# A change to a kernel

A Trainium2 kernel in raw Bass. Each change is traced through the code before it is run; then its result is given, and at the end why.

## The inputs

From the reference program:

~~~python
D_MODEL = 1024
BATCH = 1
SEQ = 256
DEPTH = 1
DEC_BATCH = 8
DEC_SEQ = 4
PAST_LEN = 2048
PAGE_SIZE = 128
N_META = 16
EPS = 1e-6
NEG_INF = -1e30
A_HEADS = 8
A_KV_HEADS = 2
A_HEAD_DIM = 64
A_GROUP = A_HEADS // A_KV_HEADS
WINDOW = 128
ATTN_BLOCK = 128
ROPE_THETA = 500000.0
ROPE_DIM = A_HEAD_DIM // 4
META_PAD = ATTN_BLOCK - N_META
B_HEADS = 4
B_KEY_DIM = 64
B_VAL_DIM = 128
GATE_RANK = 16
GATE_NORMALIZER = 16.0
GLA_CHUNK = 64
PEER_HEADS = 8
PEER_KEYS = 128
PEER_EXPERTS = PEER_KEYS * PEER_KEYS
PEER_QDIM = 128
PEER_HALF = PEER_QDIM // 2
PEER_TOPK = 16
PEER_BLOCK = 256
A_Q_WIDTH = A_HEADS * A_HEAD_DIM
A_KV_WIDTH = A_KV_HEADS * A_HEAD_DIM
B_QK_WIDTH = B_HEADS * B_KEY_DIM
B_V_WIDTH = B_HEADS * B_VAL_DIM
PROJ_SIZES = (A_Q_WIDTH, A_KV_WIDTH, A_KV_WIDTH, B_QK_WIDTH, B_QK_WIDTH, B_V_WIDTH, B_V_WIDTH, GATE_RANK, D_MODEL, D_MODEL)
PROJ_COLS = sum(PROJ_SIZES)
kernel_name = 'hybrid_swa_gla_peer_step'
_drawn_inputs = setup_inputs
def setup_inputs(seed: int = 0) -> dict:
    key = jax.random.key(seed)
    ks = jax.random.split(key, 21)
    def nrm(k, shape, scale):
        return jax.random.normal(k, shape, jnp.float32) * scale
    return {
        'x_prompt': nrm(ks[0], (BATCH, SEQ, D_MODEL), 1.0),
        'x_sample': nrm(ks[1], (DEC_BATCH, DEC_SEQ, D_MODEL), 1.0),
        'cache_k_window': nrm(ks[2], (DEPTH, DEC_BATCH, WINDOW, A_KV_HEADS, A_HEAD_DIM), 1.0),
        'cache_v_window': nrm(ks[3], (DEPTH, DEC_BATCH, WINDOW, A_KV_HEADS, A_HEAD_DIM), 1.0),
        'state_gla': nrm(ks[4], (DEPTH, DEC_BATCH, B_HEADS, B_KEY_DIM, B_VAL_DIM), 0.5),
        'meta_tokens': nrm(ks[5], (N_META, D_MODEL), 1.0),
        'g_norm_mix': 1.0 + nrm(ks[6], (DEPTH, D_MODEL), 0.05),
        'w_in': nrm(ks[7], (DEPTH, D_MODEL, PROJ_COLS), D_MODEL ** -0.5),
        'w_gate_up': nrm(ks[8], (DEPTH, GATE_RANK, B_QK_WIDTH), GATE_RANK ** -0.5),
        'b_gate': nrm(ks[9], (DEPTH, B_QK_WIDTH), 0.1),
        'attn_sinks': nrm(ks[10], (DEPTH, A_HEADS), 0.5),
        'g_gla_norm': 1.0 + nrm(ks[11], (DEPTH, B_VAL_DIM), 0.05),
        'w_branch_a': nrm(ks[12], (DEPTH, A_Q_WIDTH, D_MODEL), A_Q_WIDTH ** -0.5),
        'w_branch_b': nrm(ks[13], (DEPTH, B_V_WIDTH, D_MODEL), B_V_WIDTH ** -0.5),
        'w_out': nrm(ks[14], (DEPTH, D_MODEL, D_MODEL), D_MODEL ** -0.5),
        'g_norm_ffn': 1.0 + nrm(ks[15], (DEPTH, D_MODEL), 0.05),
        'w_peer_q': nrm(ks[16], (DEPTH, D_MODEL, PEER_HEADS * PEER_QDIM), D_MODEL ** -0.5),
        'peer_sub_keys': nrm(ks[17], (DEPTH, PEER_HEADS, 2, PEER_KEYS, PEER_HALF), PEER_HALF ** -0.5),
        'peer_u': nrm(ks[18], (DEPTH, PEER_EXPERTS, D_MODEL), D_MODEL ** -0.5),
        'peer_v': nrm(ks[19], (DEPTH, PEER_EXPERTS, D_MODEL), PEER_HEADS ** -0.5),
        'g_norm_final': 1.0 + nrm(ks[20], (D_MODEL,), 0.05),
    }
def setup_inputs(seed=0):
    import zlib
    import numpy as np
    out = dict(_drawn_inputs(seed))
    spreads = {}
    factors = {'attn_sinks': 8.0}
    for name, (base, spread) in spreads.items():
        noise = np.random.default_rng([zlib.crc32(name.encode()), seed]).standard_normal(out[name].shape)
        drawn = base * np.exp(spread * noise) if base else spread * noise
        out[name] = __import__('jax').numpy.asarray(drawn.astype(out[name].dtype))
    for name, factor in factors.items():
        out[name] = (out[name] * factor).astype(out[name].dtype)
    return out
~~~

## The kernel

This version passes the check below. Parts that the changes do not touch are left out, as marked.

~~~python
from contextlib import ExitStack
import numpy as np
import concourse.bass as bass
from concourse import mybir
F32 = mybir.dt.float32
F32R = mybir.dt.float32r
I32 = mybir.dt.int32
U32 = mybir.dt.uint32
ALU = mybir.AluOpType
ACT = mybir.ActivationFunctionType
AX_X = mybir.AxisListType.X
P = 128
D = 1024
KT = D // P
SEQ, META, DEC_B, DEC_T = 256, 16, 8, 4
SAMP = DEC_B * DEC_T
PAST, META_PAD, WINDOW = 2048, 112, 128
AH, AKV, AD = 8, 2, 64
# ... lines 19 to 22 left out
CHUNK = 64
RANK = 16
PH, PK, TOPK = 8, 128, 16
# ... lines 26 to 30 left out
A, B, C = 0, 1, 2
COL = (0, 128, 256)
# ... lines 33 to 37 left out
TILES = (A, B, C)
ORDER = (C, A, B)
# ... lines 40 to 43 left out
CST_AT, _n = {}, 0
for _name, _w in CST.items():
    CST_AT[_name] = (_n, _w)
    _n += _w
CST_COLS = _n
E8_COLS = 8 * P
def shape_constants():
# ... lines 51 to 66 left out
    step = q % DEC_T
    for grp in range(2):
        key = np.arange(160)[None]
        new = (key - 128) // DEC_T == grp * 4 + q // 32
        new = new & ((key - 128) % DEC_T <= step)
        c["mask_s"][:, grp * 160:grp * 160 + 160] = np.where(np.where(key < 128, key >= step, new), 0.0, NEG)
# ... lines 73 to 92 left out
def psum_jobs():
    jobs = [("gvecT", "v")]
    jobs += [(f"hT{t}.{half}", "v") for t in (A, B) for half in range(2)] + [("kv0", "a")]
# ... lines 96 to 118 left out
AT = {name: i for i, (name, _) in enumerate(JOBS)}
DRAINS = {k: [n for n, e in JOBS if e == k] for k in "vax"}
ORDINAL = {n: i + 1 for e in "vax" for i, n in enumerate(DRAINS[e])}
DRAINER = dict(JOBS)
RING = 3
UNITS = [("kv", 0, None), ("q", 1, None), ("vb", 2, None), ("gb", 0, "kv2"), ("qkb", 1, "qc3"), ("ga0", 2, "vbT3"),
         ("ga1", 0, "gb3"), ("gr0", 1, "qb1"), ("gr1", 2, "ga3"), ("wa", 3, "pvB"), ("wb", 4, "pvB"), ("wo0", 0, "ga7"),
         ("wo1", 5, "o2"), ("wq0", 6, "o1"), ("wq1", 0, "woC"), ("wo0b", 2, "gr7"), ("wo1b", 3, "za7")]
SLOT_OF = {n: s for n, s, _ in UNITS}
NS = 8
GROUPS = 32
# ... lines 130 to 138 stand in the diff
    return (8, 9, 0, 1, 2, 3)[(q - EARLY) % 6] if q < WIDER else (4, 5, 6, 7, 8, 9, 0, 1, 2, 3)[(q - WIDER) % NB]
USES = [sum(slot_of(p) == slot_of(q) for p in range(q + 1)) for q in range(NQ)]
BEFORE = [max((p for p in range(q) if slot_of(p) == slot_of(q)), default=None) for q in range(NQ)]
def pick_of(q):
    i = q % GROUPS
    if q // GROUPS == 0:
        return i // 8 + 4 * (i % 8 // 2), i % 2
    if q // GROUPS == 1:
        return i % 16, i // 16
    return i // 2, i % 2
SHARED = [(8, 1)[q // GROUPS] if q < 2 * GROUPS else 2 for q in range(NQ)]
# ... lines 150 to 157 stand in the diff
def half_of(k):
# ... lines 159 to 166 stand in the diff
    i, every = q - route_at(n), 1 if n == 2 else 2
    return (i // every,) if 0 <= i < 14 * every and i % every == 0 else ()
def list_at(n):
    return route_at(n) + (14 if n == 2 else 27)
WORK = []
MERGES = [f"z{_s}{_m}" for _s in "ab" for _m in range(KT)]
MERGE_AT = (-1, -1, 0, 1, 2, 3, 3, 4, 5, 6, 7, 7, 8, 9, 10, 10)
for _i, _z in enumerate(MERGES):
# ... lines 175 to 191 stand in the diff
WORK_ORDINAL = {n: i + 1 for e in "va" for i, n in enumerate(WORK_DRAINS[e])}
def pieces_of(job, last):
    if job == "pq1":
# ... lines 195 to 201 stand in the diff
def work_until(e, q):
    return [w[0] for w in WORK if w[1] == e and w[3] == q]
def hybrid_step(nc, x_prompt, x_sample, cache_k, cache_v, state_gla, meta_tokens, g_mix, w_in, w_gate_up, b_gate,
                sinks, g_gla, w_a, w_b, w_out, g_ffn, w_pq, sub_keys, peer_uv, g_final, cst_in,
                y_prompt, y_sample, nk_prompt, nv_prompt, ns_prompt, nk_sample, nv_sample, ns_sample):
    with ExitStack() as ctx:
# ... lines 208 to 216 left out
        def sem(name):
            return ctx.enter_context(nc.semaphore(name))
        ps = ctx.enter_context(nc.psum_tensor("ps", [P, 8, 512], F32))
        (cst, x, hT, gvec, gT, stat, xqc, gq, gfq, cstat, fst, keys), at = place(
            SB_BASE, ("cst", [P, CST_COLS]), ("x", [P, 2, D]), ("hT", [P, KT, NT]), ("gvec", [19, P]), ("gT", [P, 19]),
            ("stat", [P, 4, 4]), ("xqc", [P, 256]), ("gq", [P, 256]), ("gfq", [P, 256]),
# ... lines 223 to 226 left out
        (yaT, ybT, mT, ring), room_at = place(at, ("yaT", [P, AG, NO]), ("ybT", [P, BH, NO]), ("mT", [P, KT, AB]),
# ... lines 228 to 255 left out
        (mq, mTc), _ = place(marks["mq"], ("mq", [P, 256]), ("mTc", [P, KT, SAMP]))
# ... lines 257 to 261 left out
        (sgb,), _ = place(marks["gate"], ("sgb", [P, KT, AB]))
# ... lines 263 to 270 left out
        (e8, cand, pick, lists, idx, wT), at = place(
            at, ("e8", [P, 8, P], F32R), ("cand", [P, 2, TOPK * TOPK]), ("pick", [P, 2, TOPK, TOPK]),
            ("lists", [P, 4, 8, TOPK]), ("idx", [P, N_UNITS, GROUPS], I32), ("wT", [P, N_UNITS, GROUPS]))
# ... lines 274 to 279 left out
        (htc,), _ = place(marks["mq"], ("htc", [P, KT, SAMP]))
        (h2q,), _ = place(marks["eb"], ("h2q", [P, 256]))
        tslots = [nc.alloc_sbuf_tensor_at(f"tslot{i}", [P, 4096], F32, offset=t) for i, t in enumerate(t_at)]
# ... lines 283 to 288 left out
        (h2, hla), _ = place(t_at[1], ("h2", [P, 2, D]), ("hla", [P, 2, D], F32R))
# ... lines 290 to 295 left out
        xq = (h2[:, 0, :].rearrange("p (q e) -> p q e", q=4), h2[:, 1, :].rearrange("p (q e) -> p q e", q=4),
              xqc[:, :].rearrange("p (q e) -> p q e", q=1))
# ... lines 298 to 314 left out
        y_out = [sem(f"y_out{i}") for i in range(len(FINALS))]
# ... lines 316 to 350 left out
        def take(eng, job):
            eng.wait_ge(filled, AT[job] + 1)
            return ps[:, AT[job] % 8, :]
# ... lines 354 to 358 left out
        def work_bank(job):
            return ps[:, WORK[WORK_AT[job]][4], :]
# ... lines 361 to 363 left out
        def work_release(ins, job):
            ins.then_inc(work_drained[WORK[WORK_AT[job]][1]], 1)
        def work_need(eng, job):
            eng.wait_ge(work_drained[WORK[WORK_AT[job]][1]], WORK_ORDINAL[job])
# ... lines 368 to 395 left out
        def _(sp):
# ... lines 397 to 401 left out
            sp.dma_start(x[:, B, :], x_prompt[0, 128:256, :]).then_inc(x_in[B], 16)
            sp.dma_start(xc[0:SAMP, :], x_sample.rearrange("b t d -> (b t) d")).then_inc(x_in[C], 16)
            sp.dma_start(xc[SAMP:SAMP + META, :], meta_tokens).then_inc(x_in[C], 16)
            for unit, i, last in UNITS:
                if last in WORK_AT:
                    sp.wait_ge(work_filled, WORK_AT[last] + 1)
                elif last:
                    sp.wait_ge(filled, AT[last] + 1)
# ... lines 410 to 413 left out
                if unit == "ga0":
                    sp.wait_ge(roped, 3)
                    need(sp, "kv0", "kv1", "kv2")
                    for c0, prompt, sample in ((512, nk_prompt, nk_sample), (640, nv_prompt, nv_sample)):
                        sp.dma_start(prompt[0, 0].rearrange("s g d -> s (g d)"),
                                     qkv[:, B, c0:c0 + P]).then_inc(mixer_out, 16)
                        sp.dma_start(sample[0, :, WINDOW - DEC_T:WINDOW].rearrange("b t g d -> b t (g d)"),
                                     qkv[0:SAMP, C, c0:c0 + P]).then_inc(mixer_out, 16)
# ... lines 422 to 445 left out
            for i, (t, parts) in enumerate(FINALS):
                sp.wait_ge(y_ready, i + 1)
                n, p0 = len(parts), parts[0]
# ... lines 449 to 458 left out
        def _(pool):
# ... lines 460 to 496 left out
            def gather(q):
# ... lines 498 to 511 left out
                if q == EARLY + 1:
                    pool.wait_ge(merged, KT)
# ... lines 514 to 525 left out
        def _(pe):
# ... lines 527 to 551 left out
            def turn_normed(t):
                pe.wait_ge(rows_normed, t + 1)
                r = ROWS[t]
                for half in range(2):
                    bank = open_(f"hT{t}.{half}").rearrange("p (k r) -> p k r", k=4)
                    for k in range(4):
                        c0 = (4 * half + k) * P
# ... lines 559 to 620 left out
            def quarters_of(unit, job, rows):
# ... lines 622 to 624 left out
                for k in range(KT):
                    for c in range(4):
                        c0 = (c % 2) * 256
# ... lines 628 to 657 left out
            def attend(t):
# ... lines 659 to 670 left out
                for i, second in enumerate((A, C if t == A else B)):
                    n = P if i == 0 else ROWS[second]
                    for g in range(AKV):
                        c0 = 640 + g * AD
                        ins = pe.matmul(bank[g * AD:g * AD + AD, :], qkv[0:n, second, c0:c0 + AD],
# ... lines 676 to 693 left out
            quarters_of("ga", "cga", hT[:, :, 256:NO])
            attend(A)
            scores(B)
# ... lines 697 to 702 left out
            for grp in range(2):
# ... lines 704 to 708 left out
                close(pe.matmul(bank[:, 0:P], pnT[:, grp, :], qkv[0:SAMP, C, 640:768], start=False, stop=True))
# ... lines 710 to 714 left out
            attend(B)
            for t in ORDER:
                bank, r = open_(f"keT{t}").rearrange("p (c d) -> p c d", c=4), ROWS[t]
                need(pe, "kb1")
                for p in range(2):
                    ins = pe.transpose(bank[0:r, p, :], ket[:, p, COL[t]:COL[t] + r], ident)
                close(ins)
            for t in ORDER:
# ... lines 723 to 725 left out
                for h in range(BH):
                    ins = pe.matmul(bank[0:r, h * r:h * r + r], kt[:, h // 2, COL[t]:COL[t] + r],
                                    qh[:, h, COL[t]:COL[t] + r], start=True, stop=True)
                close(ins)
            first_gate(5)
            chunks = [(C, SAMP, META), (A, 0, CHUNK), (A, CHUNK, CHUNK), (B, 0, CHUNK), (B, CHUNK, CHUNK)]
            need(pe, "keT1", "vb2")
            for n, (t, r0, r) in enumerate(chunks):
# ... lines 734 to 743 left out
            for h in range(BH):
                lanes = slice(SAMP * h, SAMP * h + SAMP)
                pe.matmul(bank[lanes, 0:BV], ats[:, h, :], vb[0:SAMP, C, h * BV:h * BV + BV], start=True, stop=False)
# ... lines 747 to 752 left out
            quarters_of("gr", "cgr", hT[:, :, 256:NO])
# ... lines 754 to 759 left out
            def sample_update(p):
                pe.wait_ge(decayed, 1)
                pe.wait_ge(vblk_ready, 2 * p + 2)
                for i in range(2):
                    bank = open_(f"us{p}.{i}")
                    for hh in range(2):
                        lanes, rows = slice(BK * hh, BK * hh + BK), slice(64 * hh, 64 * hh + SAMP)
                        ins = pe.matmul(bank[lanes, :], ke[rows, C, p, lanes], vblks[hh][:, 4 * i:4 * i + 4, :],
                                        start=True, stop=True)
                    close(ins)
            def read_states(t):
# ... lines 771 to 773 left out
                for h in range(BH):
                    cols = slice(h * BV, h * BV + BV)
                    pe.matmul(bank[:, cols], atm[:, t, h, :], vb[:, t, cols], start=True, stop=False)
                    for c in range(2):
                        r0 = c * CHUNK
                        ins = pe.matmul(bank[r0:r0 + CHUNK, cols], qh[:, h, COL[t] + r0:COL[t] + r0 + CHUNK],
# ... lines 780 to 793 left out
            read_states(B)
# ... lines 795 to 801 left out
            turn_read(B)
# ... lines 803 to 825 left out
            for half in range(2):
# ... lines 827 to 829 left out
                for b in range(2):
                    c0 = 256 * b + PK * half
                    for c in range(4):
                        ins = pe.matmul(bank[32 * c:32 * c + 32, c0:c0 + PK], qpc[lanes, b, 32 * c:32 * c + 32],
# ... lines 834 to 842 left out
                    ins = pe.matmul(bank[:, 16 * k:16 * k + 16], lists[:, k].rearrange("p i k -> p (i k)"), C_("gcol"),
                                    start=True, stop=True)
                return ins
            def spread_half(bank, w):
                pe.wait_ge(routed, 2 + w)
                for i in range(2):
# ... lines 849 to 855 stand in the diff
                if t == B:
# ... lines 857 to 867 stand in the diff
                if part == 0:
                    unit_ready(pe, "wq0")
                work_need(pe, f"tA{part}")
                for k in (2 * part, 2 * part + 1):
                    for hh in range(2):
                        ins = pe.matmul(bank[:, hh * P:hh * P + P], w[:, k, hh * P:hh * P + P],
                                        hT[:, k, COL[A]:COL[A] + P], start=(k == 0 and hh == 0), stop=True,
                                        skip_group_check=True)
                return ins
            def head_scores(bank, n):
                h0 = 2 * ((n - 1) % 4)
                for half in range(2):
# ... lines 880 to 882 left out
                    for hh in range(2):
                        k0 = 256 * hh + PK * half
                        ins = pe.matmul(bank[:, k0:k0 + PK], qp[lanes, hh, :], keysT[lanes, h0 + hh, :],
# ... lines 886 to 894 left out
            def spread_rows(k):
                q = SPREADS[k]
                t, g = TILE_OF[q // GROUPS], pick_of(q)[0]
                rows, v = (hlc[:, :], g % 4) if t == C else (hl[t][:, g // 8, :], g % 8)
                if q in (0, GROUPS, 5 * GROUPS):
                    pe.wait_ge(h2_split, ORDER.index(t) + 1)
                if 0 < q < GROUPS:
                    pe.wait_ge(dotted, q)
                elif k >= 2:
                    pe.wait_ge(dotted, SPREADS[k - 1])
                if q == GROUPS:
                    last_drained((2, 3), q - 2)
                for n in range(2):
                    cols = slice(512 * n, 512 * n + 512)
                    ins = pe.matmul(ps[:, half_of(k) + n, :], e8[:, v, :], rows[:, cols], start=True, stop=True)
                ins.then_inc(spread, 1)
            def last_drained(banks, q):
                for b in banks:
                    work_need(pe, [w[0] for w in WORK if w[2] < q and w[4] == b][-1])
            def combine(q):
                u, s = q // GROUPS, slot_of(q)
# ... lines 916 to 929 stand in the diff
                                    start=opens, stop=True, skip_group_check=True)
                ins.then_inc(combined, 1)
            def out_quarter(out, t, i, part):
                unit = f"wo{i // 2}b"
                unit_ready(pe, unit)
                w = slot(unit, KT)
                for k in range(4 * part, 4 * part + 4):
                    c0 = i % 2 * 256
                    ins = pe.matmul(out[:, 0:256], mT[:, k, COL[t]:COL[t] + P], w[:, k, c0:c0 + 256],
                                    start=(k == 0), stop=(k == KT - 1))
                return ins
            def turn_rows(out, t, half):
                pe.wait_ge(rows_normed, 4 + t)
                bank = out.rearrange("p (k r) -> p k r", k=4)
                for k in range(4):
                    c0 = (4 * half + k) * P
                    ins = pe.transpose(bank[:, k, :], h2[:, t, c0:c0 + P], ident)
                return ins
            def turn_quarter(out, i):
                work_need(pe, f"wA{i}")
                for m in range(2):
                    c0 = 256 * i + m * P
                    ins = pe.transpose(out[:, m * P:m * P + P], x[:, A, c0:c0 + P], ident)
                return ins
            def work(job, part):
                i, bank = WORK_AT[job], WORK[WORK_AT[job]][4]
                for earlier in WORK[i - 1::-1] if i and part == 0 else ():
                    if earlier[4] == bank:
                        work_need(pe, earlier[0])
                        break
                out, n = work_bank(job), int(job[-1])
                if job.startswith("za"):
                    ins = branch(out[:, 0:AB], "wa", n, yaT)
                elif job.startswith("zb"):
                    ins = branch(out[:, 0:AB], "wb", n, ybT)
                elif job[0:2] in ("wA", "wB"):
                    pe.wait_ge(merged, KT)
                    ins = out_quarter(out, "AB".index(job[1]), n, part)
                elif job[0:2] == "tA":
                    ins = turn_quarter(out, n)
                elif job[0:2] == "hB":
                    ins = turn_rows(out, B, n)
# ... lines 972 to 978 stand in the diff
                elif job.startswith("list"):
                    ins = spread_lists(out, n)
                elif job in ("la1", "lb1"):
                    ins = spread_half(out, int(job == "lb1"))
                else:
                    t, parts = FINALS[n]
                    pe.wait_ge(fin_ssq, n + 1)
                    ins = pe.matmul(out[:, 0:len(parts)], C_("quad"), fst[:, t, 0, parts[0]:parts[0] + len(parts)],
                                    start=True, stop=True)
                if part == len(PIECES[job]) - 1:
                    ins.then_inc(work_filled, 1)
            spread_rows(0)
            for job, part in pieces_from(-1):
                work(job, part)
            for q in range(NQ):
                if q == FULL_AT[1] + 4:
                    pe.wait_ge(acc_read, 2)
                if q + 1 in SPREADS and q + 1 < GROUPS:
                    spread_rows(SPREADS.index(q + 1))
                if q + 2 in SPREADS and q + 2 >= GROUPS:
                    spread_rows(SPREADS.index(q + 2))
# ... lines 1000 to 1006 stand in the diff
                assert DRAINS["a"][a_at[0]] == job, (job, DRAINS["a"][a_at[0]])
                a_at[0] += 1
                return take(act, job)
            a_at, spare = [0], mT[:, 0:4, 0:256]
            def copy(out, in_, job):
# ... lines 1012 to 1014 left out
            def load_sqrt():
                act.activation(stat[:, 3, 1:2], eps, ACT.Sqrt)
            def squares(t):
                act.wait_ge(x_in[t], 32 if t == C else 16)
# ... lines 1019 to 1027 left out
            load_sqrt()
# ... lines 1029 to 1053 left out
            for t in TILES:
                r = ROWS[t]
                bank = drains(f"qT{t}").rearrange("p (j r) -> p j r", j=AG)
                copy(qT[:, :, COL[t]:COL[t] + r], bank[:, :, 0:r], f"qT{t}")
# ... lines 1058 to 1073 left out
            def turn(t):
# ... lines 1075 to 1085 left out
                copy(yaT[:, :, COL[t]:COL[t] + P], bank, job)
# ... lines 1087 to 1102 left out
            turn(B)
            for t in ORDER:
                job, r = f"keT{t}", ROWS[t]
                bank = drains(job).rearrange("p (c d) -> p c d", c=4)
                if t == C:
                    act.activation(ke[64:64 + SAMP, C], bank[0:SAMP, 0:2, :], ACT.Copy)
                copy(ke[0:r, t], bank[0:r, 0:2, :], job)
            for mt in range(5, KT):
                keep_gate(mt)
            load_sqrt()
            bank = take(act, "o2")
            act.activation(ybq[:, :], bank[:, 0:BV], ACT.Square, scale=BV ** -0.5,
                           accum_out=oss[:, C, 0, 0:1]).then_inc(o_squared, 1)
            act.wait_ge(o_squared, 1)
            rms(oss[:, C, 2, 0:1], oss[:, C, 0, 0:1]).then_inc(o_root, 1)
# ... lines 1118 to 1122 left out
            for t in (A, B):
# ... lines 1124 to 1132 left out
            act.activation(sgq[:, 0, :], xqc[:, :], ACT.Square, scale=D ** -0.5, accum_out=cstat[:, 0:1]
# ... lines 1134 to 1146 left out
            for half, part in enumerate((hiq, loq)):
                for c in range(4):
                    ins = act.activation(hlc[64 * half:64 * half + 32, 256 * c:256 * c + 256],
                                         part[32 * c:32 * c + 32, :].bitcast(F32), ACT.Copy)
            ins.then_inc(h2_split, 1)
            def list_exp(n):
                act.wait_ge(fv_ready, lists_made(n))
                scale = stat[:, A, 3:4] if TILE_OF[n] == A else 1.0
# ... lines 1155 to 1160 left out
            def high_rows(t):
                act.wait_ge(rows_normed, 4 + t)
                if t == B:
                    act.wait_ge(work_filled, WORK_AT["wB3"] + 1)
                for half in range(2):
                    act.activation(hl[t][:, half, :], h2[:, t, :], ACT.Copy).then_inc(h2_high, 1)
            def row_squares(t):
                act.wait_ge(x2_ready, 3)
                act.activation(h2[:, t, :], x[:, t, :], ACT.Square, scale=D ** -0.5, accum_out=stat[:, t, 0:1]
                               ).then_inc(ssq_done, 1)
            def quarter_squares(i):
                work_need(act, f"wA{i}")
                cols = slice(256 * i, 256 * i + 256)
                act.activation(h2[:, A, cols], x[:, A, cols], ACT.Square, scale=D ** -0.5,
# ... lines 1175 to 1180 left out
            def weigh(q):
                u, s = q // GROUPS, q % NS
# ... lines 1183 to 1189 left out
                if q == GROUPS:
                    act.wait_ge(weights_listed, 2)
                elif q == GROUPS + 16:
                    act.wait_ge(weights_listed, 3)
                elif q % GROUPS == 0:
# ... lines 1195 to 1200 left out
            def keep_work(job):
                n = int(job[-1])
                if job.startswith("fq"):
                    final_root(n)
                    return
                bank = work_take(act, job)
                if job[0] == "t":
                    for m in range(2):
                        k = 2 * n + m
                        ins = act.activation(hT[:, k, COL[A]:COL[A] + P], bank[:, m * P:m * P + P], ACT.Copy,
                                             scale=gT[:, 8 + k:9 + k])
                    work_release(ins, job)
                elif job[0] == "h":
                    out = hT[:, 4 * n:4 * n + 4, COL[B]:COL[B] + P]
                    work_release(act.activation(out, bank.rearrange("p (k r) -> p k r", k=4), ACT.Copy), job)
                elif job.startswith("pq"):
                    if n > 1:
                        act.wait_ge(work_filled, WORK_AT[f"ps{n - 1}"] + 1)
# ... lines 1219 to 1225 left out
            def quarter_rows(t, part):
                if part == 0:
                    act.wait_ge(h2_split, 2 + t)
                for c in range(4):
                    ins = act.activation(xq[t][32 * c:32 * c + 32, part, :],
                                         x[32 * part:32 * part + 32, t, 256 * c:256 * c + 256], ACT.Copy)
                if part == 3:
                    ins.then_inc(xq_ready, 1)
            def final_squares(i):
                t, parts = FINALS[i]
                act.wait_ge(acc_read, i + 1)
                for part in parts:
                    ins = act.activation(junk[:, part, :], xq[t][:, part, :], ACT.Square, scale=D ** -0.5,
                                         accum_out=fst[:, t, 0, part:part + 1])
                ins.then_inc(fin_ssq, 1)
# ... lines 1241 to 1248 stand in the diff
                weigh(q)
                for job in work_until("a", q):
                    keep_work(job)
                if q in FIRST_ROUTE and 10 in FIRST_ROUTE[q][1]:
                    half_exp(FIRST_ROUTE[q][0])
# ... lines 1254 to 1256 left out
                if q in QUARTER_AT:
                    quarter_squares(QUARTER_AT.index(q))
                if q == ROUTE_FROM[0] + 1:
                    root(A, 4)
                if q in HIGH_AT:
                    high_rows(HIGH_AT.index(q))
                if q == 55:
                    row_squares(B)
                    root(B, 5)
                if q - 3 in FULL_AT:
# ... lines 1267 to 1274 stand in the diff
            def link(ins):
                links[0] += 1
                ins.then_inc(v_step, 1)
                dve.wait_ge(v_step, links[0])
            def drains(job):
# ... lines 1280 to 1294 left out
            def keep_normed(t):
                r = ROWS[t]
                for half in range(2):
                    job = f"hT{t}.{half}"
                    bank = drains(job).rearrange("p (k r) -> p k r", k=4)
                    gain = gT[:, 4 * half:4 * half + 4].unsqueeze(2).broadcast_to([P, 4, r])
                    release(dve.tensor_tensor(hT[:, 4 * half:4 * half + 4, COL[t]:COL[t] + r], bank[:, :, 0:r], gain,
                                              ALU.mult), job)
            norm(A)
            norm(B)
            keep_normed(A)
            norm(C)
            keep_normed(B)
            keep_normed(C)
# ... lines 1309 to 1344 left out
            for c0, n, w in ((0, 4, CHUNK), (256, DEC_B, DEC_T), (288, 1, META)):
                b = bcum[:, :, c0:c0 + n * w].rearrange("p a (n w) -> p a n w", w=w)
                out = ket[:, :, c0:c0 + n * w].rearrange("p a (n w) -> p a n w", w=w)
# ... lines 1348 to 1350 left out
            for t in TILES:
                job, r = f"kT{t}", ROWS[t]
                bank = drains(job)
                if t == C:
                    dve.tensor_copy(kTs[:, :], bank[:, 0:SAMP])
                dve.tensor_copy(kz[0:AD, 0, COL[t]:COL[t] + r], bank[0:AD, 0:r])
                release(dve.tensor_copy(kz[AD:P, 1, COL[t]:COL[t] + r], bank[AD:P, 0:r]), job)
# ... lines 1358 to 1370 left out
            for p in range(2):
                job = f"qb{p}"
                bank = drains(job)
                for hh in range(2):
                    lanes = slice(hh * BK, hh * BK + BK)
                    ins = dve.scalar_tensor_tensor(out=qh[lanes, 2 * p + hh, :], in0=bank[lanes, 0:NT],
# ... lines 1377 to 1408 left out
            for b in range(DEC_B):
                c0 = (b % 4) * 32
                ins = dve.tensor_copy(qzs[:, b, c0:c0 + 32], qs[:, b // 4, c0:c0 + 32])
# ... lines 1412 to 1429 left out
            row_max(B)
# ... lines 1431 to 1433 left out
            for grp in range(2):
                job = f"spT{grp}"
                bank = drains(job)
                for b in range(4):
                    c0 = b * 32
                    dve.tensor_copy(pz[:, grp, b * P + c0:b * P + c0 + 32], bank[:, c0:c0 + 32])
# ... lines 1440 to 1444 left out
            for grp in range(2):
                job = f"soT{grp}"
                bank = drains(job)
                for g in range(AKV):
                    lanes = slice(g * AD, g * AD + AD)
                    c0 = 256 + grp * 16
                    out = yaT[lanes, :, c0:c0 + 16].rearrange("p j (b t) -> p j b t", t=DEC_T)
# ... lines 1452 to 1465 left out
            last = [288 + META - 1, CHUNK - 1, 2 * CHUNK - 1, 3 * CHUNK - 1, 4 * CHUNK - 1]
# ... lines 1467 to 1510 left out
            def sample_state(p):
                for i in range(2):
                    job = f"us{p}.{i}"
                    bank = drains(job).rearrange("p (b e) -> p b e", b=4)
                    part = s0[:, p, 4 * i:4 * i + 4, :]
# ... lines 1516 to 1567 left out
            def norm_rows(t):
                dve.wait_ge(scale_ready, t + 1)
                dve.scalar_tensor_tensor(out=h2[:, t, :], in0=x[:, t, :], scalar=stat[:, t, 3:4], in1=gffn[:, :],
# ... lines 1571 to 1578 left out
            def top16_round(n, values, out, index):
                if n == 0:
                    return dve.max(out[:, 0:8], values)
                if n == 1:
                    return dve.max_index(index[:, 0:8], out[:, 0:8], values)
# ... lines 1584 to 1587 left out
                return dve.max_index(index[:, 8:16], out[:, 8:16], values)
# ... lines 1589 to 1606 left out
            def numbers(w, stage):
# ... lines 1608 to 1613 left out
                elif stage == 1:
                    ins = dve.tensor_copy(fijf[:, :, :], fij[:, :, :])
                elif stage == 2:
# ... lines 1617 to 1619 left out
                elif stage == 3:
                    number = sif[:, :, :].unsqueeze(2).broadcast_to([P, 2, TOPK, TOPK])
                    ins = dve.tensor_tensor(pick[:, :, :, :], pick[:, :, :, :], number, ALU.mult)
                elif stage == 4:
# ... lines 1624 to 1640 left out
            def half_step(w, step):
                if step < 5:
                    best_keys(1, step, (w,))
                elif step < 11:
                    best_sums(step - 5, (w,))
                    if step == 10:
# ... lines 1647 to 1649 left out
                elif step == 11:
# ... lines 1651 to 1662 left out
            def route_step(n, step):
                since(links[0])
                if step < 5:
                    best_keys(n, step)
                elif step < 11:
                    best_sums(step - 5)
                    if step == 10:
                        since(links[0])
                        weights_begin()
                elif step < 13:
                    for stage in range(6):
                        numbers(step - 11, stage)
# ... lines 1675 to 1681 left out
            for step in range(14):
                route_step(0, step)
# ... lines 1684 to 1692 left out
            def dot(q):
# ... lines 1694 to 1697 left out
                rows = ps[:, half:half + 2, :]
                u = uv[slot_of(q)][:, 0:D].rearrange("p (a b) -> p a b", a=2)
                dve.tensor_tensor_reduce(u, rows, u, 1.0, 0.0, ALU.mult, ALU.add, dots[:, s:s + 1]).then_inc(dotted, 1)
            def drain_work(job, q):
# ... lines 1702 to 1707 left out
                elif job[0] == "w":
                    t = "AB".index(job[1])
                    part = x[:, t, 256 * n:256 * n + 256]
                    work_release(dve.tensor_tensor(part, part, bank[:, 0:256], ALU.add), job)
# ... lines 1712 to 1714 left out
                elif job[0] == "l":
                    if n == 1:
                        work_release(take_half(int(job == "lb1"), bank), job)
# ... lines 1718 to 1721 left out
            def routing(q):
                w, steps = FIRST_ROUTE.get(q, (0, ()))
                if q == ROUTE_FROM[0]:
                    work_need(dve, "ps1")
                for step in steps:
                    half_step(w, step)
                for n in range(2, N_UNITS):
                    steps = steps_at(n, q)
                    if 0 in steps:
                        work_need(dve, f"ps{n}")
                    for step in steps:
                        route_step(n, step)
            def add_sums(i):
                t, parts = FINALS[i]
                dve.wait_ge(combined, FULL_AT[i])
                if i in (1, 2):
# ... lines 1738 to 1748 stand in the diff
                n, p0 = len(parts), parts[0]
                work_need(dve, f"fq{i}")
                link(dve.reciprocal(fst[:, t, 3, p0:p0 + n], fst[:, t, 2, p0:p0 + n]))
                for part in parts:
                    ins = dve.scalar_tensor_tensor(out=xq[t][:, part, :], in0=xq[t][:, part, :],
                                                   scalar=fst[:, t, 3, part:part + 1], in1=gfq[:, :], op0=ALU.mult,
                                                   op1=ALU.mult)
                ins.then_inc(y_ready, 1)
            def low_rows(t):
                dve.wait_ge(h2_high, 2 * t + 2)
                dve.tensor_tensor(hl[t][64:P, 0, :], h2[0:64, t, :], hl[t][0:64, 0, :].bitcast(F32), ALU.subtract)
                dve.tensor_tensor(hl[t][0:64, 1, :], h2[64:P, t, :], hl[t][64:P, 1, :].bitcast(F32), ALU.subtract
                                  ).then_inc(h2_split, 1)
            for q in range(NQ):
                dot(q)
                if q == ROUTE_FROM[0]:
                    sum_quarters()
                if q == ROUTE_FROM[0] + 2:
# ... lines 1767 to 1770 left out
                if q == NORM_AT[B]:
                    row_scale(B)
                    norm_rows(B)
                for job in work_until("v", q):
                    if job not in ("la1", "lb1"):
                        drain_work(job, q)
                if q in LOW_AT:
                    low_rows(LOW_AT.index(q))
                routing(q)
                for job in ("la1", "lb1"):
                    if job in work_until("v", q):
                        drain_work(job, q)
                if q - 2 in FULL_AT:
# ... lines 1784 to 1791 stand in the diff
_OUTS = [(1, SEQ, D), (DEC_B, DEC_T, D), (1, 1, WINDOW, AKV, AD), (1, 1, WINDOW, AKV, AD), (1, 1, BH, BK, BV),
         (1, DEC_B, WINDOW, AKV, AD), (1, DEC_B, WINDOW, AKV, AD), (1, DEC_B, BH, BK, BV)]
def kernel(**inputs):
    import concourse.bacc as bacc
    from concourse.bass_utils import run_bass_kernel_spmd
# ... lines 1797 to 1805 left out
    for i, shape in enumerate(_OUTS):
# ... lines 1807 to 1809 left out
    return tuple(r.results[0][f"out_{i}"] for i in range(len(_OUTS)))
~~~

## The check

Each version is built for the chip and then run in the instruction-level simulator with its race detector on. The run must end, and the outputs must be finite and agree with the reference within bounds. A version can fail by a data race, a semaphore race, a deadlock, NaN or inf, wrong values, a read of memory that it has not written, or a refusal by the build. The simulator fills memory that was never written with NaN and refuses most reads of bytes that still belong to an earlier tile. The race detector takes semaphore waits and drains, with what follows from them, as order. Queue order serves between TensorE's matmuls and transposes, except in the row-tile case below; on another engine it does not order a compute instruction's write after an earlier compute instruction's read, whatever the distance. It also counts as data races, when nothing orders them, two engines on one PSUM bank and 32-partition quadrant, reads included; two matmuls from different row tiles of one tiling mode into one bank and quadrant; and two Pool instructions in which different Q7 cores both read or both write the same 16 partitions, the cores being counted from each operand's start partition. A wait on an engine's compute instruction covers its earlier compute instructions. Most reads of SBUF or PSUM bytes last written under another tensor's name are refused, padding included.

## Change 1, to the kernel above

~~~diff
--- before.py
+++ after.py
@@ -130,9 +130,9 @@
 N_UNITS = 9
 TILE_OF = (C, A, A, A, A, B, B, B, B)
 NQ = N_UNITS * GROUPS
-SUM_BANK = {C: 4, A: 6, B: 4}
+SUM_AT = {C: ((4, 0),) * 4, A: ((6, 0), (6, 256), (7, 0), (7, 256)), B: ((4, 0), (4, 256), (5, 0), (6, 0))}
 NB = 10
-EARLY, WIDER = 16, 40
+EARLY, WIDER = 16, 34
 def slot_of(q):
     if q < EARLY:
         return q % 4
@@ -150,8 +150,8 @@
 SPREADS = [q for q in range(NQ) if q % GROUPS % SHARED[q] == 0]
 SPREAD_OF = [sum(p <= q for p in SPREADS) - 1 for q in range(NQ)]
 HALF_ROUTE = (((0, 1, 2, 3), (4, 5, 6, 7), (8, 9, 10, 11), (12,)),
-              tuple((step,) for step in range(13)))
-ROUTE_FROM = (22, 30, 43)
+              ((0, 1), (2, 3), (4, 5), (6, 7), (8, 9), (10,), (11,), (12,)))
+ROUTE_FROM = (22, 30, 38)
 FIRST_ROUTE = {ROUTE_FROM[w] + i: (w, steps) for w in range(2) for i, steps in enumerate(HALF_ROUTE[w])}
 QUARTER_AT = (15, 16, 18, 20)
 NORM_AT, HIGH_AT, LOW_AT = (27, 56), (28, 66), (30, 74)
@@ -159,8 +159,8 @@
     return 0 if SPREADS[k] < GROUPS else 2 * ((k + 1) % 2)
 def lists_made(n):
     return n + 1 if n == 0 else n + 2
-FINALS = [(C, (0,)), (A, (0, 1, 2, 3)), (B, (0, 1)), (B, (2, 3))]
-FULL_AT = [GROUPS, 5 * GROUPS, NQ - 16, NQ]
+FINALS = [(C, (0,)), (A, (0, 1, 2, 3)), (B, (0, 1)), (B, (2,)), (B, (3,))]
+FULL_AT = [GROUPS, 5 * GROUPS, NQ - 16, NQ - 8, NQ]
 def route_at(n):
     return ROUTE_FROM[2] if n == 2 else 60 + 30 * (n - 3)
 def steps_at(n, q):
@@ -175,17 +175,17 @@
     WORK += [(_z, "v", MERGE_AT[_i], MERGE_AT[_i] + 2, (5, 6, 7, 2)[_i % 4])]
 WORK += [("wA0", "v", 13, 14, 5), ("wA1", "v", 14, 15, 6), ("wA2", "v", 16, 17, 7), ("wA3", "v", 18, 19, 5),
          ("tA0", "a", 15, 16, 2), ("tA1", "a", 16, 17, 2), ("tA2", "a", 18, 19, 6), ("tA3", "a", 19, 20, 2),
-         ("pq1", "a", 20, 21, 3), ("ps1", "a", 21, 21, 7), ("la1", "v", 25, 25, 2), ("lb1", "v", 42, 42, 5)]
-for _i, _b in enumerate((6, 7, 6, 7)):
-    WORK += [(f"wB{_i}", "v", 24 + 2 * _i, 25 + 2 * _i, _b)]
-WORK += [("hB0", "a", 57, 57, 5), ("hB1", "a", 58, 58, 4), ("pq2", "a", 33, 34, 5), ("ps2", "a", 37, 38, 5),
+         ("pq1", "a", 20, 21, 3), ("ps1", "a", 21, 21, 7), ("la1", "v", 25, 25, 2), ("lb1", "v", 37, 37, 5)]
+for _i, _b in enumerate((6, 5, 6, 7)):
+    WORK += [(f"wB{_i}", "v", 23 + 2 * _i, (25, 27, 29, 31)[_i], _b)]
+WORK += [("hB0", "a", 57, 57, 5), ("hB1", "a", 58, 58, 4), ("pq2", "a", 33, 34, 5), ("ps2", "a", 35, 36, 5),
          ("fq0", "a", 36, 37, 4)]
 for _n in range(2, N_UNITS):
     _q, _l = route_at(_n), list_at(_n)
     if _n > 2:
-        WORK += [(f"pq{_n}", "a", _q - 8, _q - 7, 5 if _q < 160 else 7), (f"ps{_n}", "a", _q - 4, _q - 3, 4 if _q < 160 else 6)]
+        WORK += [(f"pq{_n}", "a", _q - 8, _q - 7, 5 if _q < 160 else 7), (f"ps{_n}", "a", _q - 4, _q - 3, 4 if _q < 160 else 7)]
     WORK += [(f"list{_n}", "v", _l, _l + 1, 5 if _l < 156 else 7)]
-WORK += [(f"fq{_i}", "a", FULL_AT[_i] + 4, FULL_AT[_i] + 5, 6) for _i in range(1, 3)] + [("fq3", "a", NQ, NQ, 6)]
+WORK += [(f"fq{_i}", "a", FULL_AT[_i] + 4, FULL_AT[_i] + 5, 7) for _i in range(1, 4)] + [("fq4", "a", NQ, NQ, 7)]
 WORK.sort(key=lambda w: w[2])
 WORK_AT = {w[0]: i for i, w in enumerate(WORK)}
 WORK_DRAINS = {e: [w[0] for w in WORK if w[1] == e] for e in "va"}
@@ -195,7 +195,7 @@
         return 16, 18, 19, 20
     if job == "wA1":
         return last, last
-    return (last - 1, last) if job[0] == "w" else (last,)
+    return (last - 1, last) if job[0] == "w" or job[:2] == "pq" else (last,)
 PIECES = {w[0]: pieces_of(w[0], w[2]) for w in WORK}
 def pieces_from(q):
     return [(w[0], i) for w in WORK for i, at in enumerate(PIECES[w[0]]) if at == q]
@@ -849,7 +849,7 @@
                     ins = pe.matmul(bank[:, 16 * i:16 * i + 16], lists[:, 2 * i + w].rearrange("p i k -> p (i k)"),
                                     C_("gcol"), start=True, stop=True)
                 return ins
-            def head_queries(bank, n):
+            def head_queries(bank, n, hh):
                 t, h0 = TILE_OF[n], 2 * ((n - 1) % 4)
                 unit, w = f"wq{h0 // 4}", slot(f"wq{h0 // 4}", KT)
                 unit_ready(pe, unit)
@@ -857,11 +857,10 @@
                     work_need(pe, "hB1")
                 else:
                     work_need(pe, "tA3")
-                for hh in range(2):
-                    c0 = (h0 + hh) % 4 * P
-                    for k in range(KT):
-                        ins = pe.matmul(bank[:, hh * P:hh * P + P], w[:, k, c0:c0 + P], hT[:, k, COL[t]:COL[t] + P],
-                                        start=(k == 0), stop=(k == KT - 1))
+                c0 = (h0 + hh) % 4 * P
+                for k in range(KT):
+                    ins = pe.matmul(bank[:, hh * P:hh * P + P], w[:, k, c0:c0 + P], hT[:, k, COL[t]:COL[t] + P],
+                                    start=(k == 0), stop=(k == KT - 1))
                 return ins
             def first_queries(bank, part):
                 w = slot("wq0", KT)
@@ -916,14 +915,14 @@
                 g, w = pick_of(q)
                 t = TILE_OF[u]
                 part = 0 if t == C else g // 4
-                opens = TILE_OF.index(t) == u and w == 0 and g % (16 if t == C else 8) == 0
+                opens = TILE_OF.index(t) == u and w == 0 and g in {C: (0,), A: (0, 8), B: (0, 8, 12)}[t]
                 if q == 32:
                     last_drained((6, 7), q)
                 if q == 160:
                     last_drained((4, 5), q)
                 pe.wait_ge(wz_ready, q + 1)
                 pe.wait_ge(uv_landed[s], 16 * USES[q])
-                bank, c0 = SUM_BANK[t] + part // 2, part % 2 * 256
+                bank, c0 = SUM_AT[t][part]
                 for c in range(4):
                     ins = pe.matmul(ps[32 * c:32 * c + 32, bank, c0:c0 + 256], wz[q % NS],
                                     uv[s][:, D + 256 * c:D + 256 * c + 256],
@@ -972,7 +971,7 @@
                 elif job == "pq1":
                     ins = first_queries(out, part)
                 elif job.startswith("pq"):
-                    ins = head_queries(out, n)
+                    ins = head_queries(out, n, part)
                 elif job.startswith("ps"):
                     work_need(pe, f"pq{n}")
                     ins = head_scores(out, n)
@@ -1000,7 +999,7 @@
                 combine(q)
                 for job, part in pieces_from(q):
                     work(job, part)
-            work("fq3", 0)
+            work("fq4", 0)
         @block.scalar
         def _(act):
             def drains(job):
@@ -1241,8 +1240,6 @@
             def final_root(i):
                 t, parts = FINALS[i]
                 job, n, p0 = f"fq{i}", len(parts), parts[0]
-                if i == len(FINALS) - 1:
-                    load_sqrt()
                 bank = work_take(act, job)
                 work_release(rms(fst[:, t, 2, p0:p0 + n], bank[:, 0:n]), job)
             for q in range(NQ):
@@ -1267,8 +1264,9 @@
                     final_squares(FULL_AT.index(q - 3))
                 if 80 <= q < 88:
                     quarter_rows((q - 80) // 4, q % 4)
-            final_squares(3)
-            final_root(3)
+            load_sqrt()
+            final_squares(4)
+            final_root(4)
         @block.vector
         def _(dve):
             links, v_at = [0], [0]
@@ -1738,11 +1736,13 @@
                     dve.wait_ge(xq_ready, i)
                 n, p0 = len(parts), parts[0]
                 if t == C:
-                    out, sums = xqc[:, :], ps[:, SUM_BANK[t], 0:256]
+                    out, sums = xqc[:, :], ps[:, SUM_AT[t][0][0], 0:256]
+                elif n == 1:
+                    out, sums = h2[:, t, 256 * p0:256 * p0 + 256], ps[:, SUM_AT[t][p0][0], 0:256]
                 elif n == 2:
-                    out, sums = h2[:, t, 256 * p0:256 * p0 + 512], ps[:, SUM_BANK[t] + p0 // 2, :]
+                    out, sums = h2[:, t, 256 * p0:256 * p0 + 512], ps[:, SUM_AT[t][p0][0], :]
                 else:
-                    out, sums = h2[:, t, :].rearrange("p (a b) -> p a b", a=2), ps[:, SUM_BANK[t]:SUM_BANK[t] + 2, :]
+                    out, sums = h2[:, t, :].rearrange("p (a b) -> p a b", a=2), ps[:, SUM_AT[t][0][0]:SUM_AT[t][0][0] + 2, :]
                 dve.tensor_tensor(out, out, sums, ALU.add).then_inc(acc_read, 1)
             def final_rows(i):
                 t, parts = FINALS[i]
@@ -1784,8 +1784,8 @@
                     add_sums(FULL_AT.index(q - 2))
                 if q - 6 in FULL_AT:
                     final_rows(FULL_AT.index(q - 6))
-            add_sums(3)
-            final_rows(3)
+            add_sums(4)
+            final_rows(4)
 _INS = ["x_prompt", "x_sample", "cache_k_window", "cache_v_window", "state_gla", "meta_tokens", "g_norm_mix", "w_in",
         "w_gate_up", "b_gate", "attn_sinks", "g_gla_norm", "w_branch_a", "w_branch_b", "w_out", "g_norm_ffn",
         "w_peer_q", "peer_sub_keys", "peer_uv", "g_norm_final"]
~~~

### Trace

1. The hunks, in order.
- `SUM_AT` replaces `SUM_BANK`: A stays in banks 6 and 7, and B moves from banks 4 and 5 to bank 4 (parts 0, 1), bank 5 (part 2) and bank 6 (part 3). `WIDER` goes from 40 to 34, which changes uv slot indices.
- `HALF_ROUTE[1]` shrinks from 13 steps on 13 q's to 8 q's. `ROUTE_FROM[2]` goes from 43 to 38.
- `FINALS` and `FULL_AT` gain a fifth entry: (B,(2,)) at NQ-8 and (B,(3,)) at NQ.
- `WORK`: `lb1` moves to q 37, `wB*` to 23, 25, 27, 29 with banks 6, 5, 6, 7, and `ps2` to 35. Late `ps` and all `fq1..fq4` move to bank 7.
- `pieces_of`: every `pq` job except pq1 now has two pieces.
- `head_queries` takes one head per piece.
- `combine` uses `SUM_AT` and a new set of opening g values.
- `work("fq4", 0)`, `final_squares(4)`, `final_root(4)`, `add_sums(4)` and `final_rows(4)` follow the new count; `load_sqrt` moves out of `final_root` to before `final_squares(4)`.
- `add_sums` gets an `n == 1` branch.

2. B sums: does each region start cleanly? For B, `opens` needs u = 5, w = 0 and g in (0, 8, 12). With `pick_of` giving `i // 2, i % 2`, these are q = 160, 176 and 184. At q 160, start=True on all four column strips clears bank 4 in all quadrants. Part 1 (g = 4, q = 168) writes columns 256..511 with start=False; the bits are clear there, so it overwrites, as the Trainium skill's PSUM page states. Part 2 opens bank 5 at 176, and part 3 opens bank 6 at 184. A opens at g = 0 and g = 8, banks 6 and 7, as before. This closes.

3. Bank 6 belongs to A until A's sums are read. Can B's opening at 184 overwrite them? DVE reads banks 6 and 7 in `add_sums(1)` at q = 162. PE has `if q == FULL_AT[1] + 4: pe.wait_ge(acc_read, 2)`, at q = 164. That wait precedes both q 184 and the first late work in bank 7 (`fq1` at 164, then pq7 at 171). No work from 164 on uses bank 6. Closed by the `acc_read` wait.

4. Completion counts: u = 8 covers q 256..287. Parts 0 and 1 end at q 271, part 2 at 279, part 3 at 287, matching 272, 280 and 288. `add_sums(2)` reads bank 4 only and `add_sums(3)` bank 5 only, while PE is writing other banks. fq3 is issued at 284 and kept by ACT at 285, after `final_squares(3)` at 283. `final_rows(3)` runs at 286. fq4 has drain index 288, outside the loop, and the tail handles it. The counts hold.

5. Moved `wB` jobs. Pieces are at (22,23), (24,25), (26,27), (28,29); DVE drains are at 25, 27, 29, 31. Is drain order equal to ordinal order? DVE order by `WORK` is wB0 (23), la1 (25, added first), wB1 (25), wB2, wB3. At q 25 the DVE loop drains wB0 first and la1 after `routing`. The order agrees. wB2 in bank 6 waits for wB0, already drained at 25. A's first opening at 32 calls `last_drained((6, 7), q)`, which covers wB2 and wB3. Closed.

6. `lb1` at 37 against the second half route: steps start at 30, eight q's, the last `(12,)` at q = 37. DVE drains lb1 at 37 after `routing(37)`, and the third route starts at 38. ps2 is issued at 35 and kept at 36, before `work_need(dve, "ps2")` at 38. pq2 pieces fall at 32 and 33 in bank 5; the previous bank 5 job is wB1, issued at 25. The order in bank 5 is wB1, pq2, ps2, lb1, each issued before the next job's first piece. These all advance.

7. Slots: with `WIDER` = 34, q 33 gives (33-16)%6 = 5, slot 3, then q 34 gives slot 4. `USES` and `BEFORE` are recomputed. Slots 4..7 now receive gathers six q's earlier; the guards inside `gather` are left out, so their cover over the earlier bytes cannot be settled here.

8. Two-piece `pq`: is the split itself sound? Piece 0 starts at head 0 and finishes its k loop, piece 1 clears the bits but not the data and writes the other 128 columns. Only the last piece increments `work_filled`. The numbers are right.

9. The split also moves the wait for the previous user of the bank. `work` does this at `part == 0`: `for earlier in WORK[i - 1::-1] ... if earlier[4] == bank: work_need(pe, earlier[0])`. `WORK` is sorted by the last piece, while part 0 is issued one q earlier. Can an entry before a `pq` in `WORK`, in the same bank, have the same last q? Then it would not yet be issued.
- pq2: last 33; the earlier bank 5 entry is wB1 at 25. Fine.
- pq3: `route_at(3)` = 60, last = 52, bank 5, pieces 51 and 52.
- `list2`: `list_at(2)` = `route_at(2) + 14` = 38 + 14 = 52, with `5 if _l < 156`, so bank 5, last 52, DVE drain 53.
The loop over `_n` adds list2 for n = 2 before pq3 for n = 3. The sort on `w[2]` is stable, so list2 stands directly before pq3.

10. Running PE at q = 51: `pieces_from(51)` contains (pq3, 0), since `PIECES["pq3"]` is (51, 52). `PIECES["list2"]` is (52,), so list2 is not issued yet. In `work("pq3", 0)` the backward scan starts at list2, bank 5 equals bank 5, and PE executes `work_need(pe, "list2")`, a wait on `work_drained["v"]` for `WORK_ORDINAL["list2"]`.

11. Could that count be met otherwise? DVE releases one increment per job in order, and list2 is its own ordinal; every earlier v job gives one fewer. The next increment comes from DVE draining list2 at q = 53, which needs list2 in PSUM. PE issues that only at q = 52, behind the blocked wait. The dependency is circular. Before the change list2 sat at 43 + 14 = 57 and pq3 was a single piece at 52, so no such pair existed.

12. Remaining `pq` jobs: pq4 has pieces 81, 82 (list3 at 87); pq5 111, 112 (list4 at 117); pq6 141, 142 (list5 at 147); pq7 171, 172 in bank 7 (fq1 at 164, list6 at 177); pq8 201, 202 (list7 at 207). None shares its last q. Only pq3 collides.

13. Weighing: PE's wait at q = 51 is certain on every schedule, since it follows from the job tables alone. PE stops, spreads and combines stop with it, and DVE and ACT run out of input. The only open matter met earlier is slot reuse from q 34, whose guards are unseen and show no printed fault. Forecast: a deadlock on `list2` inside `work("pq3", 0)`.

Verdict before the run: it deadlocks (chance of passing: 2 in 100).

### Result

The version deadlocked.

~~~text
DeadlockException: Deadlock detected!
simulate(): machine quiescent with 8 timeline(s) still parked — deadlock:
  Core 0: PE waits for DVE, DVE waits for PE.
  Core 0: PE is stuck at I-3393 (EventSemaphore, just before kernel.py:862): work_drained_v (Sem186) is 26 and must be >= 27. DVE I-8753 (TensorCopy, kernel.py:1677) would add 1, but comes 1 instruction after I-8752, where DVE is stuck; 6 more instructions would add to it.
  Core 0: DVE is stuck at I-8752 (TensorCopy, kernel.py:1676): work_filled (Sem185) is 35 and must be >= 36. PE I-3416 (Matmult, kernel.py:843) would add 1, but comes 20 instructions after I-3393, where PE is stuck; 24 more instructions would add to it.
  Core 0: PL is stuck at I-615 (EventSemaphore, just before kernel.py:520): combined (Sem193) is 52 and must be >= 53. PE I-3410 (Matmult, kernel.py:927) would add 1, but comes 15 instructions after I-3393, where PE is stuck; 235 more instructions would add to it.
  Core 0: ACT is stuck at I-6054 (EventSemaphore, just before kernel.py:1219): work_filled (Sem185) is 35 and must be >= 37. PE I-3416 (Matmult, kernel.py:843) would add 1, but comes 20 instructions after I-3393, where PE is stuck; 24 more instructions would add to it.
  Core 0: SP is stuck at I-242 (DMACopy, kernel.py:452): y_ready (Sem198) is 1 and must be >= 2. DVE I-9543 (TensorScalarPtr, kernel.py:1753) would add 1, but comes 599 instructions after I-8752, where DVE is stuck; 3 more instructions would add to it.
~~~

## Trying a fix

Steps 9 to 11 found it: PE, at 26 of 27 on `work_drained_v`, waits for `list2` before `pq3`, while DVE awaits `work_filled` 36 from PE's later `list2`. The repair must separate the two jobs' banks; bank 4 is free between `fq0` and `ps3`.

~~~diff
--- before.py
+++ after.py
@@ -185,5 +185,5 @@
     if _n > 2:
         WORK += [(f"pq{_n}", "a", _q - 8, _q - 7, 5 if _q < 160 else 7), (f"ps{_n}", "a", _q - 4, _q - 3, 4 if _q < 160 else 7)]
-    WORK += [(f"list{_n}", "v", _l, _l + 1, 5 if _l < 156 else 7)]
+    WORK += [(f"list{_n}", "v", _l, _l + 1, 4 if _n == 2 else 5 if _l < 156 else 7)]
 WORK += [(f"fq{_i}", "a", FULL_AT[_i] + 4, FULL_AT[_i] + 5, 7) for _i in range(1, 4)] + [("fq4", "a", NQ, NQ, 7)]
 WORK.sort(key=lambda w: w[2])
~~~

With `list2` in bank 4, `pq3` finds `ps2`, drained at 36, as its predecessor. `list2` waits for `fq0`, drained at 37, and `ps3` at 56 waits for `list2`, drained at 53. Job order and counts stay as they are. The C sums left bank 4 before `fq0`. The risk is a second fault after q 52, in the left-out gather guards or final stores, which the deadlock hid; a pass is more likely. Chance of passing: 83 in 100.

The patched version passed the check.

The run confirms that moving `list2` to bank 4 cures the deadlock and that no later fault fails the check; the patched version was not run on a chip. No part of the change is given up. The bank waits change: `pq3` no longer waits for `list2`, and `ps3` now does, for a job issued four steps before it. The try's "must separate the two jobs' banks" is too strong: issuing the first piece of `pq3` after `list2` would also break this cycle. One correction to the forecast's "`pq3` finds `ps2`": the bank 5 job before `pq3` is `lb1`, issued and drained at 37. Its doubt about gather guards and final stores concerned left-out lines.

## Why change 1 failed

The rule is the code's own: a queue must not wait for a job that it issues later. Before the change `pq3` was one piece at 52 and `list2` stood at 57, so the backward scan met only jobs already issued. A chip would hang too, since the waits are real semaphore waits; the Trainium skill's page on debugging hangs names unsatisfiable waits as a usual cause.

The trace in hindsight. The forecast was right. Steps 9 to 11 decided it: equal last index, same bank, and part 0 issued one q before `list2`. Step 12's other pairs (82/87, 112/117, 142/147, 172/177, 202/207) also recount.

Step 6's bank 5 order holds as well, and it makes `lb1` the predecessor of `pq3` once `list2` has left the bank.

Step 7 rested on left-out guards in `gather`. The patched version keeps `WIDER` at 34, which settles that doubt for the simulator only. It likewise keeps the new `SUM_AT` banks, the five finals, the shortened half route and the two-piece `pq` jobs at their places. The trace named no second fault, and the run showed none.

To carry over. When a job in a static schedule is split so that its first piece is issued earlier, but the table stays sorted by the last piece, check each same-bank predecessor found by the backward scan: it must be fully issued before the first piece, not merely listed before the job.
